# A change to a kernel

A Trainium2 kernel in raw Bass. Each change is traced through the code before it is run; then its result is given, and at the end why.

## The inputs

From the reference program:

~~~python
D_MODEL = 2048
BATCH = 1
SEQ = 256
DEPTH = 2
N_MIXERS = 4
WIDTH = D_MODEL
EPS = 1e-6
CONV_WIDTH = 31
HG_HEAD_DIM = 128
HG_HEADS = WIDTH // HG_HEAD_DIM
HG_CHUNK = 64
DA_HEAD_DIM = 128
DA_HEADS = WIDTH // (2 * DA_HEAD_DIM)
DA_V_DIM = 2 * DA_HEAD_DIM
ROPE_THETA = 500000.0
ROPE_DIM = DA_HEAD_DIM // 4
Q_BLOCK = 128
FN_GROUPS = 8
FN_GROUP_DIM = WIDTH // FN_GROUPS
N_CONV = len(range(0, DEPTH, N_MIXERS))
N_HGRN = len(range(1, DEPTH, N_MIXERS))
N_DIFF = len(range(2, DEPTH, N_MIXERS))
N_FNET = len(range(3, DEPTH, N_MIXERS))
DEPTH_2 = 1
MEM_LEN = 256
NEG = -1e30
BIG = 1e30
NSA_HEADS = 8
NSA_KV_HEADS = 2
NSA_GROUP = NSA_HEADS // NSA_KV_HEADS
NSA_DK = 128
NSA_DV = 128
CMP_LEN = 32
CMP_STRIDE = 16
CMP_HIDDEN = 256
SEL_BLOCK = 64
SEL_TOP = 16
WINDOW = 512
NSA_QBLOCK = 64
GLA_HEADS = 4
GLA_DK = 128
GLA_DV = 256
GLA_GATE_RANK = 16
GLA_GATE_NORM = 16.0
GLA_CHUNK = 64
D_MIX = NSA_HEADS * NSA_DV + GLA_HEADS * GLA_DV
MEM_HEADS = 4
MEM_DH = 128
def setup_inputs(seed=0):
    out = dict(first_inputs(seed))
    for name, value in second_inputs(seed + 1).items():
        if name != "x":
            out[name + "_2"] = value
    return out
def setup_inputs(seed=0):
    import zlib
    import numpy as np
    out = dict(_drawn_inputs(seed))
    spreads = {}
    factors = {'conv_norm': 3.038,
     'conv_ln_g': 3.765,
     'conv_ln_b': 4.4,
     'hgrn_o_norm': 4.997,
     'b_nsa_gate_2': 3.002,
     'g_q_2': 3.324,
     'g_kc_2': 8.0,
     'g_ks_2': 6.338,
     'g_kw_2': 6.245,
     'g_nsa_out_2': 3.0,
     'b_gk_2': 4.192,
     'g_gla_out_2': 3.59,
     'g_cross_2': 8.0,
     'g_mem_2': 8.0,
     'g_cq_2': 8.0,
     'g_ck_2': 8.0,
     'g_ffn_2': 8.0}
    for name, (base, spread) in spreads.items():
        noise = np.random.default_rng([zlib.crc32(name.encode()), seed]).standard_normal(out[name].shape)
        drawn = base * np.exp(spread * noise) if base else spread * noise
        out[name] = jnp.asarray(drawn.astype(out[name].dtype))
    for name, factor in factors.items():
        out[name] = (out[name] * factor).astype(out[name].dtype)
    return out
~~~

## The kernel

This version passes the check below. Parts that the changes do not touch are left out, as marked.

~~~python
from contextlib import ExitStack
import concourse.bass as bass
from concourse import mybir
import numpy as np
import math
F32 = mybir.dt.float32
F32R = mybir.dt.float32r
ACT = mybir.ActivationFunctionType
ALU = mybir.AluOpType
AX_X = mybir.AxisListType.X
P = 128
T = 256
D = 2048
KT = D // P
GRP = 4
CW = KT * P
TAPS = 31
# ... lines 18 to 21 left out
NG = 2
EPS = 1e-6
BIG = 1e30
N_CMP, CMP_LEN, CMP_STRIDE = 15, 32, 16
# ... lines 26 to 29 left out
C_CONV = 0
# ... lines 31 to 34 left out
C_MIXB = C_MIXA + 21
C_MEM = C_MIXB + 32
C_MIXO = C_MEM + 8
C_CQ = C_MIXO + KT
C_CO = C_CQ + MEMH
C_FF = C_CO + 4
FF_PARTS = [16, 16, 12]
C_END = C_FF + sum(2 * n + KT for n in FF_PARTS)
MIXA = ["kc0", "kc1", "vc0", "vc1", "K0", "ks0", "K1", "ks1", "K2", "vs0", "K3", "vs1",
        "V0", "kw0", "V1", "kw1", "V2", "vw0", "V3", "vw1", "gate"]
R_CONV = 0
# ... lines 46 to 49 left out
R_MIXB = R_MIXA + 13
R_MEM = R_MIXB + 32
R_MIXO = R_MEM + 8
R_CQ = R_MIXO + KT
R_FF = R_CQ + MEMH
H_CONV, H_CONVY, H_HG, H_HGY, H_MIX, H_MEM, H_MIXY, H_CROSS, H_CO, H_FF = [4 * n for n in range(9)] + [33]
# ... lines 56 to 59 left out
           ("g_ck", 1), ("g_ffn", 16), ("pe_k", 32), ("pe_v", 32), ("ck2", 256), ("cv2", 256), ("gk2", 512)]
V_AT, n_ = {}, 0
for name_, w_ in V_NAMES:
# ... lines 63 to 75 stand in the diff
        c[:, K_AT[name]:K_AT[name] + a.shape[1]] = a
    p = np.arange(P)
    t = np.arange(T)
    put("ident", np.eye(P))
    put("ones", np.ones((P, P)))
    put("keep", np.tile(np.concatenate([(t % CH != 0), (t % CH != CH - 1)]).astype(float), (P, 1)))
# ... lines 82 to 95 left out
        c[:, K_AT["distc"] + 16 * tile:K_AT["distc"] + 16 * tile + N_CMP] = dc
    put("slope", np.tile(2.0 ** (-np.arange(1, 9)), (P, 1)))
# ... lines 98 to 101 left out
class At:
    def __init__(self, a, b=0, i=0):
        self.a, self.b, self.i = a, b, i
    def __add__(self, n):
        return At(self.a + n, self.b, self.i)
    def __sub__(self, n):
        return At(self.a - n, self.b, self.i)
    def times(self, n):
        return At(self.a * n, self.b * n, self.i)
    def slot(self, m):
        assert self.b % m == 0 or isinstance(self.i, int)
        return (self.a + (self.b * self.i if isinstance(self.i, int) else 0)) % m
    def turn(self, m):
        if isinstance(self.i, int):
            return At((self.a + self.b * self.i) // m)
        return At(self.a // m, self.b // m, self.i)
    @property
    def v(self):
        if self.b == 0:
            return self.a
        return self.i * self.b + self.a
def wait(eng, sem, at):
    v = at.v if isinstance(at, At) else at
    if isinstance(v, int) and v <= 0:
        return
    eng.wait_ge(sem, v)
class Steps:
    def __init__(self, eng, sem, per=0, i=0, base=0):
        self.eng, self.sem, self.per, self.i, self.base, self.n = eng, sem, per, i, base, 0
    def done(self, ins):
        ins.then_inc(self.sem, 1)
        self.n += 1
        return self.n
    def wait(self, n):
        wait(self.eng, self.sem, At(self.base + n, self.per, self.i))
    def link(self, ins):
        self.wait(self.done(ins))
    def end(self):
        assert not self.per or self.n == self.per, (self.n, self.per)
def build(nc, x_in, mem_in, stream, vectors, constants, out):
    with ExitStack() as ctx:
        def sb(name, shape, dt=F32):
# ... lines 144 to 152 stand in the diff
        VEC = sb("VEC", [P, V_COLS])
        CON = sb("CON", [P, K_COLS])
        SQ = sb("SQ", [P, 2, T])
        LR = sb("LR", [P, T])
        RR = sb("RR", [P, T])
        class Layout:
            def __init__(self, at):
                self.at = at
            def __call__(self, name, shape, dt=F32):
                t = nc.alloc_sbuf_tensor_at(name, shape, dt, offset=self.at)
                size = 4
                for s in shape[1:]:
                    size *= s
                self.at += -(-size // 32) * 32
                assert self.at <= nc.sbuf_usable_end, (name, self.at)
# ... lines 168 to 193 stand in the diff
            w = dict(K_NAMES)[name]
            return CON[:, K_AT[name] + a:K_AT[name] + (w if b is None else b)]
        def vec(name, a=0, rows=P):
            if isinstance(a, At):
                a = a.v
            if isinstance(a, int):
                return VEC[0:rows, V_AT[name] + a:V_AT[name] + a + 1]
            return VEC[0:rows, bass.ds(a + V_AT[name], 1)]
        def tile(buf, at):
            return buf[:, at.v if isinstance(at, At) else at, :]
        IDENT, ONES, EPSC = con("ident"), con("ones"), con("eps")
# ... lines 205 to 233 stand in the diff
            return G[:, r.slot(NG), 0:T]
        n_sq, n_ss, n_ln, n_rr, n_hn, n_hh = (sem(f"n_{s}") for s in ("sq", "ss", "ln", "rr", "hn", "hh"))
        class Norm:
# ... lines 237 to 241 left out
            def sq(self, k):
                return k + KT * self.n
# ... lines 244 to 246 left out
                return self.n - (self.n > 3)
            def root(self, act):
                act.wait_ge(n_ss, self.sq(KT))
# ... lines 250 to 256 stand in the diff
                    if g < KT // GRP:
                        if g >= 2:
                            dve.wait_ge(h_ready, self.fill + g - 1)
                        for k in range(GRP):
                            ft = g * GRP + k
                            ins = nc.vector.scalar_tensor_tensor(
                                HN[:, g % 2, k, :], X[:, ft, :], vec(self.gain, ft), RR[:], ALU.mult, ALU.mult)
# ... lines 264 to 281 stand in the diff
        def sum_square(pe, n, ft):
            wait(pe, n_sq, ft + n.sq(1))
            f = ft.v
            nc.tensor.matmul(A[n.bank][:, 0:T], ONES, SQ[:, ft.slot(2), :], start=(isinstance(f, int) and f == 0),
                             stop=(isinstance(f, int) and f == KT - 1), skip_group_check=True).then_inc(n_ss, 1)
        class Project:
            def __init__(self, c0, r0, n, fill, kt=KT, operand=None, ready=0):
                self.c0, self.r0, self.n, self.fill, self.kt = c0, r0, n, fill, kt
                self.operand, self.ready = operand, ready
                self.ends = int(c0 + KT == C_END)
            def pe(self, pe):
                if self.operand:
                    pe.wait_ge(ff_lo, self.ready)
# ... lines 295 to 302 stand in the diff
                with pe.Fori(1, 4) as i:
                    tiles(i, False)
                if self.n:
                    sum_square(pe, self.n, At(KT - 1))
            def act(self, act):
                def tiles(i):
                    for j in range(4):
                        r, ft = At(self.r0 + j, 4, i), At(j, 4, i)
                        split_hi(act, At(self.c0 + j + 2, 4, i))
                        if self.n:
                            taken(act, r)
                            wait(act, n_ss, ft + self.n.sq(-1))
                            nc.scalar.activation(SQ[:, ft.slot(2), :], tile(X, ft), ACT.Square).then_inc(n_sq, 1)
# ... lines 316 to 320 left out
            def dve(self, dve):
                def tiles(i):
                    for j in range(4):
                        c, r, ft = At(self.c0 + j, 4, i), At(self.r0 + j, 4, i), At(j, 4, i)
                        split_lo(dve, c + 2)
                        wait(dve, mm_done, c + 1)
                        nc.vector.tensor_tensor(tile(X, ft), tile(X, ft), gres(r), ALU.add).then_inc(g_free[r.slot(NG)], 1)
                with dve.Fori(0, 4 - self.ends) as i:
# ... lines 329 to 345 stand in the diff
            with pe.Fori(1, 4) as i:
                tiles(i, False)
            conv_sums(pe, At(KT - 1))
        def conv_sums(pe, ft):
            f = ft.v if isinstance(ft.v, int) else 1
            wait(pe, cv_done, ft + 1)
            nc.tensor.matmul(A[4][:, 0:T], ONES, tile(CV, ft), start=(f == 0), stop=(f == KT - 1), skip_group_check=True)
            wait(pe, cv_sq, ft + 1)
            nc.tensor.matmul(A[3][:, 0:T], ONES, SC[:, ft.slot(2), :], start=(f == 0), stop=(f == KT - 1),
                             skip_group_check=True).then_inc(cv_sums, 1)
        def conv_act(act):
            def square(ft):
# ... lines 358 to 374 stand in the diff
            tiles(0, True)
            with act.Fori(1, 4) as i:
                tiles(i, False)
            square(At(KT - 1))
            act.wait_ge(cv_mu, 4)
            nc.scalar.activation(LR[:], VA[:], ACT.Ln, bias=EPSC).then_inc(cv_ln, 1)
            act.wait_ge(cv_ln, 1)
            nc.scalar.activation(RR[:], LR[:], ACT.Exp, scale=-0.5).then_inc(cv_rr, 1)
            for g in range(KT // GRP):
                for k in range(GRP):
                    ft = g * GRP + k
# ... lines 386 to 427 stand in the diff
            dve.wait_ge(cv_sums, KT)
            nc.vector.tensor_scalar(MU[:], A[4][:, 0:T], 1.0 / D, None, ALU.mult).then_inc(cv_mu, 1)
            dve.wait_ge(cv_mu, 1)
            nc.vector.tensor_tensor(MM[:], MU[:], MU[:], ALU.mult).then_inc(cv_mu, 1)
            dve.wait_ge(cv_mu, 2)
# ... lines 433 to 451 stand in the diff
        OMN = at("OMN", [P, 2, HEADS])
        SA = at("SA", [P, 2, T])
        LF = at("LF", [P, 2, T])
        BC = at("BC", [P, 2, T])
        DB = at("DB", [P, 2, T])
        EQ = at("EQ", [P, 2, T])
        EK = at("EK", [P, 2, T])
# ... lines 459 to 461 left out
        KD = at("KD", [P, 2, T])
        VF = at("VF", [P, T])
        VT = at("VT", [P, 2, P])
        KX = at("KX", [P, 2, 2, P])
        SM = at("SM", [P, 2, 2, P])
        ST = at("ST", [P, 2, 3, P])
        SD = at("SD", [P, 2, P])
        SP_ = at("SP_", [P, 2, 3, P])
# ... lines 470 to 488 left out
        def head_chunk(h, m):
            return h.times(5) + (C_HG + m)
        def head_result(h, m):
            return h.times(5) + (R_HG + m)
        def hgrn_pe(pe):
# ... lines 494 to 521 left out
            def turn(h):
# ... lines 523 to 534 left out
                for d in range(2):
                    for tt in range(2):
                        n = 2 * d + tt
# ... lines 538 to 548 stand in the diff
                gemm(pe, head_chunk(h, 3), head_result(h, 3))
                if p:
                    sums(p)
# ... lines 552 to 561 stand in the diff
            sums(last)
        def hgrn_act(act):
            def gate(p):
                r = head_result(p, 4)
                wait(act, mm_done, head_chunk(p, 4) + 1)
# ... lines 567 to 645 left out
                nc.vector.scalar_tensor_tensor(SM[:].rearrange("p d t m -> p (d t m)"), A[0][:], BIG, con("tri"),
                                               ALU.min, ALU.mult).then_inc(hg_sm, 1)
# ... lines 648 to 751 left out
        at = Layout(AFTER_HN)
# ... lines 753 to 772 left out
        CF = at("CF", [P, 2, 3])
        HS = at("HS", [P, 2, 2, 2 * N_CMP])
        at = Layout(nc.sbuf_usable_end // 32 * 32 - 2 * T * 4)
        AL = at("AL", [P, T])
        RM = at("RM", [P, T])
        at = Layout(OTH_AT)
        BLH = at("BLH", [P, 2, CMP_LEN, 2 * N_CMP], F32R)
        BLL = at("BLL", [P, 2, CMP_LEN, 2 * N_CMP], F32R)
# ... lines 781 to 784 left out
        at = Layout(AFTER_HN)
        VF4 = at("VF4", [P, 4, T])
        GF = at("GF", [P, T])
        at = Layout(WORK)
        PB = at("PB", [P, 2, 528])
# ... lines 790 to 802 left out
        def mixa_result(name):
            return At(R_MIXA + results.index(name))
# ... lines 805 to 812 stand in the diff
                    wait(pe, mx_bl, 2 * kv + 2)
                    for pos in range(8):
# ... lines 815 to 823 stand in the diff
                if name == "V0":
                    pe.wait_ge(mx_hs, 2)
                    for m in range(2):
                        mm = nc.tensor.matmul(A[4][:, 0:2 * N_CMP], vecs("ck2", m * P, P), HS[:, 0, m, :], start=(m == 0), stop=(m == 1))
                    mm.then_inc(mx_c2, 1)
                if name == "V2":
                    pe.wait_ge(mx_ksq, 1)
                    nc.tensor.matmul(A[4][:, 0:2 * N_CMP], ONES, KCR[:, 1, :], start=True, stop=True).then_inc(mx_kss, 1)
                    for n4 in range(4):
                        pe.wait_ge(mx_ksq, 2 + n4)
                        mm = nc.tensor.matmul(A[n4 // 2][:, (n4 % 2) * T:(n4 % 2 + 1) * T], ONES, SQ[:, n4 % 2, :],
                                              start=True, stop=True).then_inc(mx_kss, 1)
            pe.wait_ge(mx_hs, 4)
            for head in range(2):
                for m in range(2):
                    mm = nc.tensor.matmul(A[5][0:N_CMP, head * P:(head + 1) * P], HS[:, 1, m, head * N_CMP:(head + 1) * N_CMP],
# ... lines 840 to 938 left out
            nc.vector.tensor_scalar(GT[:, 0, 0:24:3], GT[:, 0, 0:24:3], con("rowok"), None, ALU.mult).then_inc(mx_gt, 1)
# ... lines 940 to 961 left out
            def turn(p):
                wait(pe, ns_p, p + 1)
                wait(pe, ns_pta, p)
                wait(pe, ns_ptd, p)
                for b in range(2):
                    nc.tensor.transpose(A[2 + b][:, 0:P], PB[:, 0, b * P:(b + 1) * P], IDENT)
                    for tt in range(2):
                        nc.tensor.transpose(A[2 + b][:, (1 + tt) * P:(2 + tt) * P], PB[:, 1, b * T + tt * P:b * T + (tt + 1) * P], IDENT)
                    tr = nc.tensor.transpose(A[2 + b][0:N_CMP, 3 * P:4 * P], PB[:, b, 512:512 + N_CMP], IDENT)
                tr.then_inc(ns_tr, 1)
# ... lines 972 to 1000 left out
            def head(j, p, kvh, kvp):
                gemm(pe, mixb_chunk(j, 0), mixb_result(j, 0))
                if p:
                    turn(p)
                gemm(pe, mixb_chunk(j, 1), mixb_result(j, 1))
                if p:
                    values(p, kvp)
                sum_q(j)
                gemm(pe, mixb_chunk(j, 2), mixb_result(j, 2))
                if p:
                    sum_o(p, j + 1)
                scores(j, kvh)
                gemm(pe, mixb_chunk(j, 3), mixb_result(j, 3))
# ... lines 1014 to 1103 left out
                    k = st.done(nc.vector.scalar_tensor_tensor(PB[:, tt, 512:512 + N_CMP], con("distc", 16 * tt, 16 * tt + N_CMP), slope,
                                                               A[0][:, T + 16 * tt:T + 16 * tt + N_CMP], ALU.mult, ALU.add))
# ... lines 1106 to 1149 left out
        at = Layout(AFTER_OTH)
# ... lines 1151 to 1178 left out
        def gla_pe(pe):
# ... lines 1180 to 1184 left out
            def turn(h):
                wait(pe, gl_qt, h + 1)
                wait(pe, gl_rr, h - 1)
                for tt in range(2):
                    w = slice(tt * P, (tt + 1) * P)
                    nc.tensor.transpose(A[1][:, w], GKD[:, w], IDENT)
                    for m in range(2):
                        tr = nc.tensor.transpose(A[2][:, (2 * tt + m) * P:(2 * tt + m + 1) * P], OTH[:, 8 + 2 * h + m, w], IDENT)
                tr.then_inc(gl_tr, 1)
                for tt in range(2):
                    w = slice(tt * P, (tt + 1) * P)
                    mm = nc.tensor.matmul(A[0][:, w], GKD[:, w], GQT[:, h % 2, w], start=True, stop=True)
                mm.then_inc(gl_s, 1)
# ... lines 1198 to 1206 left out
            def output(h):
# ... lines 1208 to 1210 left out
                for m in range(2):
# ... lines 1212 to 1216 left out
                    mm = nc.tensor.matmul(o, GVT[:, 1, m, :], GSM[:, 1, :], start=False, stop=True)
                mm.then_inc(gl_o, 1)
            def sums(h):
                wait(pe, gl_sq, h + 1)
                wait(pe, gl_kx, min(h + 2, MEMH))
                for m in range(2):
                    mm = nc.tensor.matmul(A[1][:, T:2 * T], ONES, SQ[:, m, :], start=(m == 0), stop=(m == 1))
                mm.then_inc(gl_ss, 1)
# ... lines 1225 to 1237 stand in the diff
            output(MEMH - 1)
            sums(MEMH - 1)
            for h in range(MEMH):
# ... lines 1241 to 1243 left out
                nc.tensor.matmul(A[h // 2][:, (h % 2) * T:(h % 2 + 1) * T], ONES, SQ[:, h % 2, :], start=True, stop=True).then_inc(mk_ss, 1)
# ... lines 1245 to 1332 left out
                nc.vector.tensor_tensor_scan(GB[:], con("keep", 0, T), GA[:], 0.0, ALU.mult, ALU.add).then_inc(gl_sc, 1)
# ... lines 1334 to 1351 left out
                    ins = nc.vector.scalar_tensor_tensor(GSM[:, tt, w], A[0][:, w], BIG, con("tri", tt * P, (tt + 1) * P), ALU.min, ALU.mult)
# ... lines 1353 to 1425 left out
        at = Layout(AFTER_HN)
        QX = at("QX", [P, MEMH, T])
        LX = at("LX", [P, MEMH, T])
        at = Layout(AFTER_OTH)
        PX = at("PX", [P, 2, 2, T])
        PXT = at("PXT", [P, 2, 2, T])
        MX2 = at("MX2", [P, 2, 2])
        NX = at("NX", [P, 2, 2])
        SX = at("SX", [P, 2, 2])
        RX = at("RX", [P, 2, 2])
# ... lines 1436 to 1438 left out
        def cross_pe(pe):
# ... lines 1440 to 1445 left out
            def turn(h):
                wait(pe, cr_p, h + 1)
                wait(pe, cr_pt, h - 1)
                for tt in range(2):
                    for mt in range(2):
                        tr = nc.tensor.transpose(A[4 + h % 2][:, mt * T + tt * P:mt * T + (tt + 1) * P], PX[:, h % 2, tt, mt * P:(mt + 1) * P], IDENT)
                tr.then_inc(cr_tr, 1)
            def values(h):
                wait(pe, cr_pt, h + 1)
                for mt in range(2):
                    mm = nc.tensor.matmul(A[h // 2][:, (h % 2) * T:(h % 2 + 1) * T], CVT[:, h, mt, :], PXT[:, h % 2, mt, :],
                                          start=(mt == 0), stop=(mt == 1))
                mm.then_inc(cr_o, 1)
            def sums(h):
# ... lines 1460 to 1466 stand in the diff
            pe.wait_ge(mk_ck, MEMH)
            scores(0)
# ... lines 1469 to 1474 left out
            for cc in range(4):
                c = At(C_CO + cc)
                wait(pe, lo_ready, c + 1)
                if cc == 0:
                    pe.wait_ge(h_ready, H_CO + 1)
                wait(pe, cr_x, 2 * (cc - 1))
                for f in range(4):
# ... lines 1482 to 1490 stand in the diff
                        sum_square(pe, norm_ff, At(4 * (cc - 1) + f))
            for f in range(4):
# ... lines 1493 to 1564 left out
        at = Layout(AFTER_HN)
# ... lines 1566 to 1570 left out
        class Part:
# ... lines 1572 to 1574 left out
            def loops(self, eng, pair):
                for j in range(2):
                    pair(At(j), j == 0)
                with eng.Fori(1, self.n // 2) as i:
                    for j in range(2):
# ... lines 1580 to 1587 stand in the diff
                def high(k):
                    taken(act, k.times(2) + (self.r + 1))
                    nc.scalar.activation(tile(FHI, k), FT[:, k.slot(2), :], ACT.Copy).then_inc(ff_hi, 1)
                def pair(k, first):
# ... lines 1592 to 1604 left out
                def gated(k):
                    c, r, g = k.times(2) + self.c, k.times(2) + self.r, k + self.f0
                    taken(dve, r)
                    wait(dve, mm_done, c + 2)
                    wait(dve, ff_lo, g - 1)
                    nc.vector.tensor_tensor(FT[:, k.slot(2), :], SF[:, k.slot(2), :], gres(r + 1), ALU.mult).then_inc(g_free[(r + 1).slot(NG)], 1)
# ... lines 1611 to 1626 left out
        parts, f0, c0, r0 = [], 0, C_FF, R_FF
        for n in FF_PARTS:
            parts.append(Part(n, f0, c0, r0))
            f0, c0, r0 = f0 + n, c0 + 2 * n + KT, r0 + 2 * n + KT
        R_END = r0
# ... lines 1632 to 1660 stand in the diff
            mixb_pe(pe)
            gla_pe(pe)
            mix_out.pe(pe)
            cross_pe(pe)
            for part in parts:
# ... lines 1666 to 1681 stand in the diff
            norm_mix.high(act)
            mixa_act(act)
# ... lines 1684 to 1690 left out
            norm_ff.high(act)
            for part in parts:
# ... lines 1693 to 1704 stand in the diff
            norm_mix.scale(dve)
            mixa_dve(dve)
# ... lines 1707 to 1719 left out
    def tiles(w, k=KT):
        w = np.asarray(w)
        f = w.shape[1] // P
        out = np.zeros((f, P, KT, P), np.float32)
        out[:, :, :k] = w.reshape(k, P, f, P).transpose(2, 1, 0, 3)
        return out.reshape(f, P, CW)
# ... lines 1726 to 1735 left out
    at = np.cumsum([0, 1024, 256, 256, 256, 256, 256, 256, 24, 512, 512, 1024, 16, 1024])
# ... lines 1737 to 1761 left out
    c, f0 = C_FF, 0
# ... lines 1763 to 1776 left out
    for name, src in [("conv_norm", "conv_norm"), ("dw_b", "conv_dw_b"), ("ln_g", "conv_ln_g"),
                      ("ln_b", "conv_ln_b"), ("hgrn_norm", "hgrn_norm"), ("o_norm", "hgrn_o_norm"),
                      ("g_mix", "g_mix_2"), ("g_q", "g_q_2"), ("g_kc", "g_kc_2"), ("g_ks", "g_ks_2"),
                      ("g_kw", "g_kw_2"), ("g_nsa", "g_nsa_out_2"), ("b_gk", "b_gk_2"),
                      ("g_gla", "g_gla_out_2"), ("g_cross", "g_cross_2"), ("g_mem", "g_mem_2"),
                      ("g_cq", "g_cq_2"), ("g_ck", "g_ck_2"), ("g_ffn", "g_ffn_2")]:
# ... lines 1783 to 1809 left out
~~~

## The check

Each version is built for the chip and then run in the instruction-level simulator with its race detector on. The run must end, and the outputs must be finite and agree with the reference within bounds. A version can fail by a data race, a semaphore race, a deadlock, NaN or inf, wrong values, a read of memory that it has not written, or a refusal by the build. The simulator fills memory that was never written with NaN and refuses most reads of bytes that still belong to an earlier tile. The race detector takes semaphore waits and drains, with what follows from them, as order. Queue order serves between TensorE's matmuls and transposes, except in the row-tile case below; on another engine it does not order a compute instruction's write after an earlier compute instruction's read, whatever the distance. It also counts as data races, when nothing orders them, two engines on one PSUM bank and 32-partition quadrant, reads included; two matmuls from different row tiles of one tiling mode into one bank and quadrant; and two Pool instructions in which different Q7 cores both read or both write the same 16 partitions, the cores being counted from each operand's start partition. A wait on an engine's compute instruction covers its earlier compute instructions. Most reads of SBUF or PSUM bytes last written under another tensor's name are refused, padding included.

## Change 1, to the kernel above

~~~diff
--- before.py
+++ after.py
@@ -63,13 +63,15 @@
     V_AT[name_] = n_
     n_ += w_
 V_COLS = n_
-K_NAMES = [("ident", 128), ("ones", 128), ("keep", 2 * T), ("tri", 4 * P), ("dist1", 2 * T),
-           ("dist0", T), ("distc", 2 * 16), ("slope", 8), ("rowok", 1), ("eps", 1), ("lnsc", 1)]
+K_NAMES = [("ones", 128), ("eps", 1), ("ident", 128), ("keep", 2 * T), ("tri", 4 * P), ("dist1", 2 * T),
+           ("dist0", T), ("distc", 2 * 16), ("slope", 8), ("rowok", 1), ("lnsc", 1)]
 K_AT, n_ = {}, 0
 for name_, w_ in K_NAMES:
     K_AT[name_] = n_
     n_ += w_
 K_COLS = n_
+K_FIRST = K_AT["ident"]
+V_FIRST = V_AT["hgrn_norm"]
 def make_constants():
     c = np.zeros((P, K_COLS), np.float32)
     def put(name, a):
@@ -144,9 +146,8 @@
             return ctx.enter_context(nc.sbuf_tensor(name, shape, dt))
         def sem(name):
             return ctx.enter_context(nc.semaphore(name))
-        RAW = sb("RAW", [P, 2, CW])
-        HI = sb("HI", [P, 4, CW], F32R)
-        LO = sb("LO", [P, 4, CW], F32R)
+        RING = 4
+        HI = sb("HI", [P, RING, CW], F32R)
         X = sb("X", [P, KT, T])
         HH = sb("HH", [P, KT, T], F32R)
         HL = sb("HL", [P, KT, T], F32R)
@@ -168,26 +169,35 @@
                 return t
         WORK = -(-nc.sbuf_base // 32) * 32
         at = Layout(WORK)
+        RAW = at("RAW", [P, RING, CW])
+        at = Layout(WORK)
+        LO = at("LO", [P, RING, CW], F32R)
+        WORK = at.at
+        at = Layout(WORK)
         HN = at("HN", [P, 2, GRP, T])
         AFTER_HN = at.at
         CV = at("CV", [P, KT, T])
         SZ = at("SZ", [P, KT, T])
         VP = at("VP", [P, 2, T + 2 * PAD])
         SG = at("SG", [P, 2, T])
-        CA = at("CA", [P, 2, T])
+        CA = at("CA", [P, 6, T])
+        DW = at("DW", [P, 2, 4])
         SC = at("SC", [P, 2, T])
         MU = at("MU", [P, T])
         MM = at("MM", [P, T])
         VA = at("VA", [P, T])
         G = ctx.enter_context(nc.psum_tensor("G", [P, NG, 512], F32))
         A = [ctx.enter_context(nc.psum_tensor(f"A{n}", [P, 512], F32)) for n in range(6)]
-        raw_ready = [sem(f"raw_ready{s}") for s in range(2)]
+        raw_ready = [sem(f"raw_ready{s}") for s in range(RING)]
         hi_ready = sem("hi_ready")
         lo_ready = sem("lo_ready")
         mm_done = sem("mm_done")
         g_free = [sem(f"g_free{s}") for s in range(NG)]
         h_ready = sem("h_ready")
         s_in = sem("s_in")
+        s_x = [sem(f"s_x{g}") for g in range(KT // GRP)]
+        s_vec = sem("s_vec")
+        s_rest = sem("s_rest")
         s_mem = sem("s_mem")
         s_out = sem("s_out")
         def con(name, a=0, b=None):
@@ -205,29 +215,43 @@
         def split_hi(act, c):
             if isinstance(c.v, int) and c.v >= C_END:
                 return
-            act.wait_ge(raw_ready[c.slot(2)], (c.turn(2) + 1).times(16).v)
+            act.wait_ge(raw_ready[c.slot(RING)], (c.turn(RING) + 1).times(16).v)
             wait(act, mm_done, c - 3)
-            nc.scalar.activation(HI[:, c.slot(4), :], RAW[:, c.slot(2), :], ACT.Copy).then_inc(hi_ready, 1)
+            nc.scalar.activation(HI[:, c.slot(RING), :], RAW[:, c.slot(RING), :], ACT.Copy).then_inc(hi_ready, 1)
         def split_lo(dve, c):
             if isinstance(c.v, int) and c.v >= C_END:
                 return
             wait(dve, hi_ready, c + 1)
-            nc.vector.tensor_tensor(LO[:, c.slot(4), :], RAW[:, c.slot(2), :],
-                                    HI[:, c.slot(4), :].bitcast(F32), ALU.subtract).then_inc(lo_ready, 1)
-        def gemm(pe, c, r, h=None, kt=KT, operand=None):
+            nc.vector.tensor_tensor(LO[:, c.slot(RING), :], RAW[:, c.slot(RING), :],
+                                    HI[:, c.slot(RING), :].bitcast(F32), ALU.subtract).then_inc(lo_ready, 1)
+        def gemm(pe, c, r, kt=KT, operand=None):
             wait(pe, lo_ready, c + 1)
             wait(pe, g_free[r.slot(NG)], r.turn(NG))
             res = G[:, r.slot(NG), 0:T]
             high, low = operand or (HH, HL)
             for k in range(kt):
-                if h is not None and k % GRP == 0:
-                    pe.wait_ge(h_ready, h + k // GRP + 1)
                 w = slice(k * P, (k + 1) * P)
-                wh, wl = HI[:, c.slot(4), w], LO[:, c.slot(4), w]
+                wh, wl = HI[:, c.slot(RING), w], LO[:, c.slot(RING), w]
                 nc.tensor.matmul(res, wh, high[:, k, :], start=(k == 0), stop=False)
                 nc.tensor.matmul(res, wh, low[:, k, :], start=False, stop=False)
                 mm = nc.tensor.matmul(res, wl, high[:, k, :], start=False, stop=(k == kt - 1))
             mm.then_inc(mm_done, 1)
+        def gemm_two(pe, c, r, h):
+            wait(pe, lo_ready, c + 2)
+            for m in range(2):
+                wait(pe, g_free[(r + m).slot(NG)], (r + m).turn(NG))
+            for g in range(KT // GRP):
+                pe.wait_ge(h_ready, h + g + 1)
+                for m in range(2):
+                    res = G[:, (r + m).slot(NG), 0:T]
+                    for k in range(g * GRP, (g + 1) * GRP):
+                        w = slice(k * P, (k + 1) * P)
+                        wh, wl = HI[:, (c + m).slot(RING), w], LO[:, (c + m).slot(RING), w]
+                        nc.tensor.matmul(res, wh, HH[:, k, :], start=(k == 0), stop=False)
+                        nc.tensor.matmul(res, wh, HL[:, k, :], start=False, stop=False)
+                        mm = nc.tensor.matmul(res, wl, HH[:, k, :], start=False, stop=(k == KT - 1))
+                    if g == KT // GRP - 1:
+                        mm.then_inc(mm_done, 1)
         def taken(eng, r):
             wait(eng, g_free[r.slot(NG)], r.turn(NG) + 1)
         def gres(r):
@@ -250,7 +274,7 @@
                 nc.scalar.activation(LR[:], A[self.bank][:, 0:T], ACT.Ln, bias=EPSC, scale=1.0 / D).then_inc(n_ln, 1)
                 act.wait_ge(n_ln, self.roots() + 1)
                 nc.scalar.activation(RR[:], LR[:], ACT.Exp, scale=-0.5).then_inc(n_rr, 1)
-            def scale(self, dve):
+            def scale(self, dve, between=None):
                 dve.wait_ge(n_rr, self.roots() + 1)
                 wait(dve, mm_done, self.last + 1)
                 for g in range(KT // GRP + 1):
@@ -264,18 +288,29 @@
                         ins.then_inc(n_hn, 1)
                     if g >= 1:
                         lo_part(dve, n_hh, HN[:, (g - 1) % 2], g - 1, self.hn(0))
-            def high(self, act):
+                    if g == 1 and between:
+                        between()
+            def high(self, act, between=None):
                 for g in range(KT // GRP):
                     act.wait_ge(n_hn, self.hn(g + 1))
                     nc.scalar.activation(HH[:, g * GRP:(g + 1) * GRP, :], HN[:, g % 2], ACT.Copy).then_inc(n_hh, 1)
+                    if g == 1 and between:
+                        between()
         def lo_part(dve, hh, src, g, before=0):
             dve.wait_ge(hh, before + g + 1)
             nc.vector.tensor_tensor(HL[:, g * GRP:(g + 1) * GRP, :], src,
                                     HH[:, g * GRP:(g + 1) * GRP, :].bitcast(F32), ALU.subtract).then_inc(h_ready, 1)
-        def squares_all(act, n):
+        def squares_first(act, n):
+            for g in range(KT // GRP):
+                act.wait_ge(s_x[g], 16)
+                wait(act, n_ss, n.sq(GRP * (g - 1)))
+                nc.scalar.activation(HN[:, g % 2], X[:, g * GRP:(g + 1) * GRP, :], ACT.Square).then_inc(n_sq, GRP)
+        def sums_first(pe, n):
+            pe.wait_ge(s_in, 16)
             for ft in range(KT):
-                wait(act, n_ss, n.sq(ft - 1))
-                nc.scalar.activation(SQ[:, ft % 2, :], X[:, ft, :], ACT.Square).then_inc(n_sq, 1)
+                pe.wait_ge(n_sq, n.sq(GRP * (ft // GRP + 1)))
+                nc.tensor.matmul(A[n.bank][:, 0:T], ONES, HN[:, (ft // GRP) % 2, ft % GRP, :], start=(ft == 0),
+                                 stop=(ft == KT - 1)).then_inc(n_ss, 1)
         def sums_all(pe, n):
             for ft in range(KT):
                 sum_square(pe, n, At(ft))
@@ -295,8 +330,11 @@
                 def tiles(i, first):
                     for j in range(4):
                         ft = At(j, 4, i)
-                        gemm(pe, At(self.c0 + j, 4, i), At(self.r0 + j, 4, i),
-                             self.fill if first and j == 0 else None, self.kt, self.operand)
+                        if first and j < 2 and self.fill is not None:
+                            if j == 0:
+                                gemm_two(pe, At(self.c0), At(self.r0), self.fill)
+                        else:
+                            gemm(pe, At(self.c0 + j, 4, i), At(self.r0 + j, 4, i), self.kt, self.operand)
                         if self.n and not (first and j == 0):
                             sum_square(pe, self.n, ft - 1)
                 tiles(0, True)
@@ -329,17 +367,23 @@
                     tiles(i)
                 if self.ends:
                     tiles(3)
-        cv_tap, cv_done, cv_sq, cv_sums, cv_ln, cv_rr, cv_mu, cv_t, cv_act, cv_hh, cv_pad = (
-            sem(f"cv_{s}") for s in ("tap", "done", "sq", "sums", "ln", "rr", "mu", "t", "act", "hh", "pad"))
+        cv_tap, cv_done, cv_sq, cv_sums, cv_ln, cv_rr, cv_mu, cv_t, cv_act, cv_hh, cv_pad, cv_tap0, cv_dw = (
+            sem(f"cv_{s}") for s in ("tap", "done", "sq", "sums", "ln", "rr", "mu", "t", "act", "hh", "pad", "tap0", "dw"))
         norm_conv = Norm("conv_norm", H_CONV, -1, 5)
         norm_hg = Norm("hgrn_norm", H_HG, C_HG - 1, 5)
         conv_out = Project(C_CONVO, R_CONVO, norm_hg, H_CONVY)
+        SUMS = 3
+        def tap_sum(ft, n):
+            return CA[:, SUMS * ft.slot(2) + n, :]
         def conv_pe(pe):
             def tiles(i, first):
                 for j in range(4):
                     for m in range(3):
                         n = 3 * j + m
-                        gemm(pe, At(C_CONV + n, 12, i), At(R_CONV + n, 12, i), H_CONV if first and n == 0 else None)
+                        if not (first and n < 2):
+                            gemm(pe, At(C_CONV + n, 12, i), At(R_CONV + n, 12, i))
+                        elif n == 0:
+                            gemm_two(pe, At(C_CONV), At(R_CONV), H_CONV)
                     if not (first and j == 0):
                         conv_sums(pe, At(j - 1, 4, i))
             tiles(0, True)
@@ -358,17 +402,32 @@
                 wait(act, cv_done, ft + 1)
                 wait(act, cv_sums, ft - 1)
                 nc.scalar.activation(SC[:, ft.slot(2), :], tile(CV, ft), ACT.Square).then_inc(cv_sq, 1)
-            def tiles(i, first):
+            def first_taps(ft, r):
+                wait(act, cv_dw, ft + 1)
+                taken(act, r + 1)
+                wait(act, cv_done, ft - 1)
+                for k in range(SUMS):
+                    ins = nc.scalar.activation(tap_sum(ft, k), VP[:, ft.slot(2), k:k + T], ACT.Identity,
+                                               bias=DW[:, ft.slot(2), SUMS:] if k == 0 else 0.0, scale=DW[:, ft.slot(2), k:k + 1])
+                ins.then_inc(cv_tap0, 1)
+            def tiles(i, peeled):
                 for j in range(4):
                     ft, c, r = At(j, 4, i), At(C_CONV + 3 * j, 12, i), At(R_CONV + 3 * j, 12, i)
                     split_hi(act, c + 2)
+                    wait(act, cv_tap0, ft - 1)
                     wait(act, mm_done, c + 1)
-                    if not (first and j < 2):
+                    if not (peeled and j < 2):
                         taken(act, r - 5)
                     nc.scalar.activation(SG[:, ft.slot(2), :], gres(r), ACT.Sigmoid).then_inc(g_free[r.slot(NG)], 1)
+                    first = ft.times(TAPS).v
+                    first = slice(V_AT["dw"] + first, V_AT["dw"] + first + SUMS) if isinstance(first, int) else bass.ds(
+                        first + V_AT["dw"], SUMS)
+                    nc.scalar.activation(DW[:, ft.slot(2), 0:SUMS], VEC[:, first], ACT.Copy)
+                    nc.scalar.activation(DW[:, ft.slot(2), SUMS:], vec("dw_b", ft), ACT.Copy).then_inc(cv_dw, 1)
                     split_hi(act, c + 3)
+                    first_taps(ft, r)
                     split_hi(act, c + 4)
-                    if not (first and j == 0):
+                    if not (peeled and j == 0):
                         square(ft - 1)
                     wait(act, mm_done, c + 3)
                     nc.scalar.activation(tile(SZ, ft), gres(r + 2), ACT.Silu).then_inc(g_free[(r + 2).slot(NG)], 1)
@@ -386,42 +445,39 @@
                     act.wait_ge(cv_t, 2 * g + 2)
                     ins = nc.scalar.activation(CV[:, ft, :], CV[:, ft, :], ACT.Silu, bias=vec("ln_b", ft), scale=vec("ln_g", ft))
                 ins.then_inc(cv_act, 1)
-            for g in range(KT // GRP):
                 act.wait_ge(cv_pad, 3 + g)
                 nc.scalar.activation(HH[:, g * GRP:(g + 1) * GRP, :], CV[:, g * GRP:(g + 1) * GRP, :], ACT.Copy).then_inc(cv_hh, 1)
         def conv_dve(dve):
             nc.vector.memset(VP[:, :, 0:PAD], 0.0).then_inc(cv_pad, 1)
             nc.vector.memset(VP[:, :, PAD + T:], 0.0).then_inc(cv_pad, 1)
             dve.wait_ge(cv_pad, 2)
-            def tap(ft, k, acc, first):
+            def tap(ft, k, acc):
                 src = VP[:, ft.slot(2), k:k + T]
                 w = vec("dw", ft.times(TAPS) + k)
-                if first:
-                    return nc.vector.tensor_scalar(acc, src, w, vec("dw_b", ft) if k == 0 else None, ALU.mult,
-                                                   ALU.add if k == 0 else ALU.bypass)
                 return nc.vector.scalar_tensor_tensor(acc, src, w, acc, ALU.mult, ALU.add)
             def tiles(i):
-                st = Steps(dve, cv_tap, 4 * TAPS, i)
+                st = Steps(dve, cv_tap, 4 * (TAPS - 2), i)
                 for j in range(4):
                     ft, c, r = At(j, 4, i), At(C_CONV + 3 * j, 12, i), At(R_CONV + 3 * j, 12, i)
-                    accs = [tile(CV, ft), CA[:, ft.slot(2), :]]
+                    accs = [tap_sum(ft, n) for n in range(SUMS)]
                     def taps(a, b):
                         for k in range(a, b):
-                            if k >= 2:
-                                st.wait(st.n - 1)
-                            st.done(tap(ft, k, accs[k % 2], k < 2))
+                            if k >= 2 * SUMS:
+                                st.wait(st.n - SUMS + 1)
+                            st.done(tap(ft, k, accs[k % SUMS]))
                     split_lo(dve, c + 2)
-                    split_lo(dve, c + 3)
                     taken(dve, r)
                     wait(dve, mm_done, c + 2)
                     nc.vector.tensor_tensor(VP[:, ft.slot(2), PAD:PAD + T], gres(r + 1), SG[:, ft.slot(2), :],
                                             ALU.mult).then_inc(g_free[(r + 1).slot(NG)], 1)
-                    taken(dve, r + 1)
-                    taps(0, 16)
+                    split_lo(dve, c + 3)
+                    wait(dve, cv_tap0, ft + 1)
+                    taps(SUMS, 16)
                     split_lo(dve, c + 4)
                     taps(16, TAPS)
                     st.wait(st.n)
-                    nc.vector.tensor_tensor(tile(CV, ft), tile(CV, ft), CA[:, ft.slot(2), :], ALU.add).then_inc(cv_done, 1)
+                    st.link(nc.vector.tensor_tensor(accs[1], accs[1], accs[2], ALU.add))
+                    nc.vector.tensor_tensor(tile(CV, ft), accs[0], accs[1], ALU.add).then_inc(cv_done, 1)
                 st.end()
             with dve.Fori(0, 4) as i:
                 tiles(i)
@@ -433,19 +489,30 @@
             nc.vector.scalar_tensor_tensor(VA[:], A[3][:, 0:T], 1.0 / D, MM[:], ALU.mult, ALU.subtract).then_inc(cv_mu, 1)
             dve.wait_ge(cv_mu, 3)
             nc.vector.tensor_scalar(VA[:], VA[:], 0.0, None, ALU.max).then_inc(cv_mu, 1)
-            dve.wait_ge(cv_rr, 1)
             def wide(v):
                 return v.unsqueeze(1).broadcast_to([P, GRP, T])
-            for g in range(KT // GRP):
-                grp = CV[:, g * GRP:(g + 1) * GRP, :]
-                nc.vector.tensor_tensor(grp, grp, wide(MU[:]), ALU.subtract).then_inc(cv_t, 1)
+            def group(g):
+                return CV[:, g * GRP:(g + 1) * GRP, :]
+            def centre(g):
+                nc.vector.tensor_tensor(group(g), group(g), wide(MU[:]), ALU.subtract).then_inc(cv_t, 1)
+            def normalise(g):
                 dve.wait_ge(cv_t, 2 * g + 1)
-                nc.vector.tensor_tensor(grp, grp, wide(RR[:]), ALU.mult).then_inc(cv_t, 1)
-            for g in range(KT // GRP):
-                grp = CV[:, g * GRP:(g + 1) * GRP, :]
+                nc.vector.tensor_tensor(group(g), group(g), wide(RR[:]), ALU.mult).then_inc(cv_t, 1)
+            def gated(g):
                 dve.wait_ge(cv_act, g + 1)
-                nc.vector.tensor_tensor(grp, grp, SZ[:, g * GRP:(g + 1) * GRP, :], ALU.mult).then_inc(cv_pad, 1)
-                lo_part(dve, cv_hh, grp, g)
+                nc.vector.tensor_tensor(group(g), group(g), SZ[:, g * GRP:(g + 1) * GRP, :], ALU.mult).then_inc(cv_pad, 1)
+            last = KT // GRP - 1
+            centre(0)
+            dve.wait_ge(cv_rr, 1)
+            normalise(0)
+            centre(1)
+            for g in range(last + 1):
+                if g < last:
+                    normalise(g + 1)
+                gated(g)
+                if g + 2 <= last:
+                    centre(g + 2)
+                lo_part(dve, cv_hh, group(g), g)
         at = Layout(AFTER_HN)
         Y = at("Y", [P, KT, T])
         OML = at("OML", [P, 2, HEADS])
@@ -538,11 +605,13 @@
                         w = slice(tt * P, (tt + 1) * P)
                         mm = nc.tensor.matmul(A[0][:, n * P:(n + 1) * P], KD[:, d, w], QT[:, d, w], start=True, stop=True)
                 mm.then_inc(hg_s, 1)
-            def head(h, p, fill):
-                gemm(pe, head_chunk(h, 0), head_result(h, 0), fill)
+            def head(h, p):
                 if p:
+                    gemm(pe, head_chunk(h, 0), head_result(h, 0))
                     kv(p)
-                gemm(pe, head_chunk(h, 1), head_result(h, 1))
+                    gemm(pe, head_chunk(h, 1), head_result(h, 1))
+                else:
+                    gemm_two(pe, head_chunk(h, 0), head_result(h, 0), H_HG)
                 gemm(pe, head_chunk(h, 2), head_result(h, 2))
                 if p:
                     output(p)
@@ -552,10 +621,10 @@
                 gemm(pe, head_chunk(h, 4), head_result(h, 4))
                 turn(h)
             for j in range(4):
-                head(At(j), At(j - 1) if j else None, None if j else H_HG)
+                head(At(j), At(j - 1) if j else None)
             with pe.Fori(1, 4) as i:
                 for j in range(4):
-                    head(At(j, 4, i), At(j - 1, 4, i), None)
+                    head(At(j, 4, i), At(j - 1, 4, i))
             last = At(HEADS - 1)
             kv(last)
             output(last)
@@ -805,8 +874,12 @@
         def mixa_pe(pe):
             for n, name in enumerate(MIXA):
                 c = At(C_MIXA + n)
-                if name[0] not in "KV":
-                    gemm(pe, c, mixa_result(name), None if n else H_MIX)
+                if n == 0:
+                    gemm_two(pe, c, mixa_result(name), H_MIX)
+                elif n == 1:
+                    pass
+                elif name[0] not in "KV":
+                    gemm(pe, c, mixa_result(name))
                 else:
                     kv, part = "KV".index(name[0]), int(name[1])
                     wait(pe, lo_ready, c + 1)
@@ -815,9 +888,9 @@
                         for m in range(2):
                             w = slice((2 * pos + m) * P, (2 * pos + m + 1) * P)
                             res, l = A[2 * kv + m][:, 0:2 * N_CMP], 8 * part + pos
-                            nc.tensor.matmul(res, HI[:, c.slot(4), w], BLH[:, kv, l, :], start=(l == 0), stop=False)
-                            nc.tensor.matmul(res, HI[:, c.slot(4), w], BLL[:, kv, l, :], start=False, stop=False)
-                            mm = nc.tensor.matmul(res, LO[:, c.slot(4), w], BLH[:, kv, l, :], start=False, stop=(l == CMP_LEN - 1))
+                            nc.tensor.matmul(res, HI[:, c.slot(RING), w], BLH[:, kv, l, :], start=(l == 0), stop=False)
+                            nc.tensor.matmul(res, HI[:, c.slot(RING), w], BLL[:, kv, l, :], start=False, stop=False)
+                            mm = nc.tensor.matmul(res, LO[:, c.slot(RING), w], BLH[:, kv, l, :], start=False, stop=(l == CMP_LEN - 1))
                     mm.then_inc(mm_done, 1)
                 if name == "kc1":
                     sums_all(pe, norm_mem)
@@ -1225,13 +1298,17 @@
             pe.wait_ge(ns_lo, 8)
             gate(0)
             for h in range(MEMH):
-                gemm(pe, At(C_MEM + 2 * h), At(R_MEM + 2 * h), None if h else H_MEM)
+                if h:
+                    gemm(pe, At(C_MEM + 2 * h), At(R_MEM + 2 * h))
+                else:
+                    gemm_two(pe, At(C_MEM), At(R_MEM), H_MEM)
                 if h:
                     output(h - 1)
                 turn(h)
                 if h:
                     sums(h - 1)
-                gemm(pe, At(C_MEM + 2 * h + 1), At(R_MEM + 2 * h + 1))
+                if h:
+                    gemm(pe, At(C_MEM + 2 * h + 1), At(R_MEM + 2 * h + 1))
                 kv(h)
                 if h + 1 < MEMH:
                     gate(h + 1)
@@ -1460,7 +1537,10 @@
                 wait(pe, cr_sq, h + 1)
                 nc.tensor.matmul(A[h // 2][:, (h % 2) * T:(h % 2 + 1) * T], ONES, SQ[:, h % 2, :], start=True, stop=True).then_inc(cr_ss, 1)
             for h in range(MEMH):
-                gemm(pe, At(C_CQ + h), At(R_CQ + h), None if h else H_CROSS)
+                if h == 0:
+                    gemm_two(pe, At(C_CQ), At(R_CQ), H_CROSS)
+                elif h >= 2:
+                    gemm(pe, At(C_CQ + h), At(R_CQ + h))
                 if h:
                     sums(h - 1)
             sums(MEMH - 1)
@@ -1482,9 +1562,9 @@
                     res = A[2 + 2 * (cc % 2) + f // 2][:, (f % 2) * T:(f % 2 + 1) * T]
                     for k in range(4):
                         w = slice((f * 4 + k) * P, (f * 4 + k + 1) * P)
-                        nc.tensor.matmul(res, HI[:, c.slot(4), w], HH[:, k, :], start=(k == 0), stop=False)
-                        nc.tensor.matmul(res, HI[:, c.slot(4), w], HL[:, k, :], start=False, stop=False)
-                        mm = nc.tensor.matmul(res, LO[:, c.slot(4), w], HH[:, k, :], start=False, stop=(k == 3))
+                        nc.tensor.matmul(res, HI[:, c.slot(RING), w], HH[:, k, :], start=(k == 0), stop=False)
+                        nc.tensor.matmul(res, HI[:, c.slot(RING), w], HL[:, k, :], start=False, stop=False)
+                        mm = nc.tensor.matmul(res, LO[:, c.slot(RING), w], HH[:, k, :], start=False, stop=(k == 3))
                 mm.then_inc(mm_done, 1)
                 if cc:
                     for f in range(4):
@@ -1580,8 +1660,12 @@
                         pair(At(j, 2, i), False)
             def pe(self, pe):
                 def pair(k, first):
-                    for m in range(2):
-                        gemm(pe, k.times(2) + (self.c + m), k.times(2) + (self.r + m), H_FF if first and self.f0 == 0 and m == 0 else None)
+                    c, r = k.times(2) + self.c, k.times(2) + self.r
+                    if first and self.f0 == 0:
+                        gemm_two(pe, c, r, H_FF)
+                    else:
+                        gemm(pe, c, r)
+                        gemm(pe, c + 1, r + 1)
                 self.loops(pe, pair)
                 self.down.pe(pe)
             def act(self, act):
@@ -1632,29 +1716,33 @@
         block = ctx.enter_context(nc.Block())
         @block.sync
         def _(sp):
-            sp.dma_start(CON[:], constants).then_inc(s_in, 16)
-            sp.dma_start(VEC[:], vectors).then_inc(s_in, 16)
-            sp.dma_start(X[:], x_in).then_inc(s_in, 16)
-            for s in range(2):
+            sp.dma_start(CON[:, 0:K_FIRST], constants[:, 0:K_FIRST]).then_inc(s_in, 16)
+            for g in range(0, KT, GRP):
+                sp.dma_start(X[:, g:g + GRP, :], x_in[:, g:g + GRP, :]).then_inc(s_x[g // GRP], 16)
+            sp.dma_start(VEC[:, 0:V_FIRST], vectors[:, 0:V_FIRST]).then_inc(s_vec, 16)
+            for s in range(RING):
                 sp.dma_start(RAW[:, s, :], stream[s]).then_inc(raw_ready[s], 16)
-            with sp.Fori(1, C_END // 2) as i:
-                for s in range(2):
-                    c = At(s, 2, i)
-                    wait(sp, lo_ready, c - 1)
+            sp.dma_start(CON[:, K_FIRST:], constants[:, K_FIRST:]).then_inc(s_rest, 16)
+            sp.dma_start(VEC[:, V_FIRST:], vectors[:, V_FIRST:]).then_inc(s_rest, 16)
+            with sp.Fori(1, C_END // RING) as i:
+                for s in range(RING):
+                    c = At(s, RING, i)
+                    wait(sp, mm_done, c - (RING - 1))
                     sp.dma_start(RAW[:, s, :], stream[c.v]).then_inc(raw_ready[s], 16)
-            if C_END % 2:
-                sp.wait_ge(lo_ready, C_END - 2)
-                sp.dma_start(RAW[:, 0, :], stream[C_END - 1]).then_inc(raw_ready[0], 16)
-            taken(sp, At(R_END - 1))
-            taken(sp, At(R_END - 2))
-            sp.dma_start(out, X[:]).then_inc(s_out, 16)
-            sp.wait_ge(s_out, 16)
+            for c in range(C_END // RING * RING, C_END):
+                sp.wait_ge(mm_done, c - (RING - 1))
+                sp.dma_start(RAW[:, c % RING, :], stream[c]).then_inc(raw_ready[c % RING], 16)
+            for g in range(0, KT, GRP):
+                taken(sp, At(R_END - KT + g + GRP - 1))
+                taken(sp, At(R_END - KT + g + GRP - 2))
+                sp.dma_start(out[:, g:g + GRP, :], X[:, g:g + GRP, :]).then_inc(s_out, 16)
+            sp.wait_ge(s_out, 16 * (KT // GRP))
         @block.tensor
         def _(pe):
-            pe.wait_ge(s_in, 48)
-            sums_all(pe, norm_conv)
+            sums_first(pe, norm_conv)
             conv_pe(pe)
             conv_out.pe(pe)
+            pe.wait_ge(s_rest, 32)
             hgrn_pe(pe)
             hgrn_out.pe(pe)
             mixa_pe(pe)
@@ -1666,16 +1754,16 @@
                 part.pe(pe)
         @block.scalar
         def _(act):
-            act.wait_ge(s_in, 48)
-            squares_all(act, norm_conv)
+            squares_first(act, norm_conv)
+            act.wait_ge(s_in, 16)
             norm_conv.root(act)
-            for c in range(2):
-                split_hi(act, At(c))
-            norm_conv.high(act)
+            split_hi(act, At(0))
+            norm_conv.high(act, lambda: split_hi(act, At(1)))
             conv_act(act)
             conv_out.act(act)
             norm_hg.root(act)
             norm_hg.high(act)
+            act.wait_ge(s_rest, 32)
             hgrn_act(act)
             hgrn_out.act(act)
             norm_mix.root(act)
@@ -1693,12 +1781,13 @@
                 part.act(act)
         @block.vector
         def _(dve):
-            dve.wait_ge(s_in, 48)
-            for c in range(2):
-                split_lo(dve, At(c))
-            norm_conv.scale(dve)
+            dve.wait_ge(s_vec, 16)
+            for x in s_x:
+                dve.wait_ge(x, 16)
+            norm_conv.scale(dve, lambda: [split_lo(dve, At(c)) for c in range(2)])
             conv_dve(dve)
             conv_out.dve(dve)
+            dve.wait_ge(s_rest, 32)
             norm_hg.scale(dve)
             hgrn_dve(dve)
             hgrn_out.dve(dve)
~~~

### Trace

1. The hunks in order.
- `K_NAMES` puts ones and eps first; `K_FIRST` and `V_FIRST` split the two constant loads.
- RAW grows to 4 slots and shares bytes with LO; WORK moves past them. CA gets 6 rows, DW is new, and raw_ready gets 4 semaphores. New: `s_x`, `s_vec`, `s_rest`.
- `split_hi`, `split_lo` and `gemm` use RING; `gemm_two` interleaves two chunks over both G banks.
- `scale` and `high` take a `between`; `squares_first` and `sums_first` stage squares in HN.
- Project, hgrn, mixa, memory, cross and FF call `gemm_two` first.
- Conv: ScalarE computes taps 0 to 2, VectorE uses three sums, and the final normalisation is pipelined.
- sp: split loads, ring refill on mm_done, four output stores. Engine prologues wait on the new semaphores.

2. RAW over LO. `RAW = at(...)` and `LO = at(...)` both start at the old WORK, 4 slots of 8 KiB each. Can a read find the other name's bytes? For chunk c, the DMA writes RAW slot c%4, ScalarE reads RAW, and VectorE waits `hi_ready, c + 1`, reads RAW and writes LO at identical addresses. PE reads LO after `lo_ready`. The next DMA into the slot waits `mm_done, c - (RING - 1)`: chunk 4 waits for 1, so chunk 0 is finished; chunk 9 waits for 6, so chunk 5 is finished. Every read therefore follows a write under its own name, and the overlap inside the subtract is exact, element on element.

3. Ring counts. The wait is `(c.turn(RING) + 1).times(16)`: chunk 0 needs 16 on raw_ready[0], chunk 4 needs 32. One DMA per slot is in flight, which meets the Trainium skill's DMA page warning about sharing a semaphore among DMAs in flight. `slot(4)` and `turn(4)` need b divisible by 4: conv 12, Project 4, hgrn 20, FF 2·2 = 4. All divide. The tail loop covers the C_END remainder with the same threshold.

4. Prologue constants. PE waits `s_in, 16` before reading ONES; the X groups reach it through n_sq. ScalarE waits `s_in` before EPSC. VectorE waits s_vec and every s_x. Does ScalarE read dw or ln_g without waiting for s_vec? It passes n_hn in `high` first, which VectorE posts after s_vec. IDENT and the remaining constants are read after `s_rest, 32`, and VectorE waits that before `norm_hg.scale`, which uses hgrn_norm. The V_NAMES order is only partly printed; the later name list puts dw_b, ln_g and ln_b before hgrn_norm.

5. `squares_first`. Group 2 rewrites HN[0] after n_ss reaches sq(4) = 4, so group 0's four sums are done; group 3 waits for 8. PE waits n_sq 4, 8, 12, 16. `then_inc(n_sq, GRP)` adds 4 from one ScalarE instruction. The Trainium skill says compute semaphores step by 1; whether an increment of 4 is refused is not shown by the code. All posts come from one engine and the total is 16, matching later norms. This stays a residual risk. `norm_conv.scale` overwrites HN only after n_rr, which follows all sixteen sums.

6. First splits. VectorE's `between` at g == 1 runs split_lo(0) and split_lo(1), needing hi_ready 2. ScalarE supplies split_hi(0) before `high` and split_hi(1) after group 1, and group 1's n_hn is posted before the VectorE wait. No cycle forms. HL groups 1 to 3 follow, and PE's `gemm_two` takes them as they arrive.

7. `gemm_two`. G rows 0 and 1 are 512 fp32 each, one 2 KiB bank apiece, so the first matmul of one group does not clear the other's bits. mm_done rises c, then c+1, at the last group. It needs lo_ready c+2. Project splits c0+j+2, so its last tile supplies the next stage's first two chunks: conv_out for hgrn, hgrn_out for mixa, mix_out for cross. For memory and FF the preceding split lines are left out. g_free for r+1 needs only the release of r−1, from the stage before. mixa's n == 1 passes, yet its `sums_all(pe, norm_mem)` still follows. Memory's second gemm moves earlier and `turn(0)`, `kv(0)` remain.

8. Conv taps, tile ft. ScalarE waits cv_tap0 ft−1 before overwriting DW[ft%2], so reads from ft−2 have finished. The unsignalled first DW copy is covered by the second's cv_dw, and first_taps waits ft+1. CA slot reuse waits cv_done ft−1, covering tile ft−2's final add. VP is read after taken(r+1), posted by VectorE's VP write, itself after the pad memsets. VectorE rewrites the VP slot at ft+2, long after its `cv_tap0, ft + 1` wait and `st.wait(st.n)`. Bias and scale are `[P,1]` SBUF pointers, legal on ScalarE.

9. Tap counts. Taps 3 to 30 make 28, plus one link makes 29 = TAPS−2; per trip 116. At k = 6, st.n = 3 and the wait is 1, tap 3's count. At k = 30, st.n = 27 and the wait is 25, tap 27's. In tile 1, k = 6 has st.n = 32 and waits 30, again tap 3. The final adds wait for all taps and then the link.

10. Could conv deadlock? ScalarE issues split_hi(c+3) before first_taps; VectorE does the VP multiply before split_lo(c+3) and waits cv_tap0 afterwards. For c = 3 the chain is split_hi(5), mm_done 4, SG, split_hi(6), then taken on r+1, which VectorE posts needing mm_done 5 and lo 6 only. It advances.

11. Final normalisation. cv_t order is centre0 = 1, normalise0 = 2, centre1 = 3, normalise1 = 4, centre2 = 5, normalise2 = 6, centre3 = 7, normalise3 = 8. ScalarE waits 2, 4, 6, 8; normalise waits 1, 3, 5, 7. gated(g) waits cv_act g+1 and posts cv_pad 3+g, which ScalarE awaits before the HH copy. `centre(0)` precedes cv_rr but follows cv_sums KT, so the squares and PE reads of CV have ended.

12. Output. For g = 0, the waits on results R_END−13 and R_END−14 cover both parities of the four adds; the last group waits R_END−1 and R_END−2. Four stores reach 64.

13. SBUF shrinks: RAW's separate 16 KiB disappears against 4 KiB more CA and a small DW.

14. The riskiest access is LO over RAW, closed by `wait(sp, mm_done, c - (RING - 1))` together with the hi_ready wait. What remains open is the increment of 4 and unprinted split lookahead before memory and FF; neither gives a printed failure. The forecast is a pass.

Verdict before the run: it passes the check (chance of passing: 77 in 100).

### Result

The version passed the check.

## Why change 1 passed

A near version was refused by the build:

~~~text
ValueError: only gpsimd can initiate dmas that cast (dtypes that differ, or float32r to float32r), but attempted to cast in_=AP(tensor=DRamTensorHandle(name='stream_dram', shape=VecI64([381, 128, 2048]), dtype=dt.float32r, base_partition=0, manual_sbuf_range=None, manual_base_name=None, donated_from=None), offset=0, ap=[[2048, 128], [1, 2048]], const_val=None, runtime_checks=(), dep_tracking_offset=None) to out=AP(tensor=SBTensorHandle(name='LO', shape=VecI64([128, 4, 2048]), dtype=dt.float32r, base_partition=0, manual_sbuf_range=None, manual_base_name=None, donated_from=None), offset=0, ap=[[8192, 128], [1, 2048]], const_val=None, runtime_checks=(), dep_tracking_offset=None)
[cut]
~~~

From that version to this one:

~~~diff
--- before.py
+++ after.py
@@ -149,6 +149,4 @@
         RING = 4
         HI = sb("HI", [P, RING, CW], F32R)
-        LO = sb("LO", [P, RING, CW], F32R)
-        RAW = LO.bitcast(F32)
         X = sb("X", [P, KT, T])
         HH = sb("HH", [P, KT, T], F32R)
@@ -171,4 +169,9 @@
                 return t
         WORK = -(-nc.sbuf_base // 32) * 32
+        at = Layout(WORK)
+        RAW = at("RAW", [P, RING, CW])
+        at = Layout(WORK)
+        LO = at("LO", [P, RING, CW], F32R)
+        WORK = at.at
         at = Layout(WORK)
         HN = at("HN", [P, 2, GRP, T])
@@ -1719,5 +1722,5 @@
             sp.dma_start(VEC[:, 0:V_FIRST], vectors[:, 0:V_FIRST]).then_inc(s_vec, 16)
             for s in range(RING):
-                sp.dma_start(LO[:, s, :], stream[s].bitcast(F32R)).then_inc(raw_ready[s], 16)
+                sp.dma_start(RAW[:, s, :], stream[s]).then_inc(raw_ready[s], 16)
             sp.dma_start(CON[:, K_FIRST:], constants[:, K_FIRST:]).then_inc(s_rest, 16)
             sp.dma_start(VEC[:, V_FIRST:], vectors[:, V_FIRST:]).then_inc(s_rest, 16)
@@ -1726,8 +1729,8 @@
                     c = At(s, RING, i)
                     wait(sp, mm_done, c - (RING - 1))
-                    sp.dma_start(LO[:, s, :], stream[c.v].bitcast(F32R)).then_inc(raw_ready[s], 16)
+                    sp.dma_start(RAW[:, s, :], stream[c.v]).then_inc(raw_ready[s], 16)
             for c in range(C_END // RING * RING, C_END):
                 sp.wait_ge(mm_done, c - (RING - 1))
-                sp.dma_start(LO[:, c % RING, :], stream[c].bitcast(F32R)).then_inc(raw_ready[c % RING], 16)
+                sp.dma_start(RAW[:, c % RING, :], stream[c]).then_inc(raw_ready[c % RING], 16)
             for g in range(0, KT, GRP):
                 taken(sp, At(R_END - KT + g + GRP - 1))
~~~

The easiest place to break was the shared ring, where one span of SBUF is the DMA target for the raw chunk and then holds the float32r low part.

The passing version gives that span two names at one address. `RAW = at("RAW", [P, RING, CW])` takes the default F32, and `LO = at("LO", [P, RING, CW], F32R)` restarts at the same WORK. Thus `sp.dma_start(RAW[:, s, :], stream[s])` has an F32 destination and no bitcast.

The near version wrote `sp.dma_start(LO[:, s, :], stream[s].bitcast(F32R))`. Its message names `stream_dram` and `LO`, both `dt.float32r`, and says that only gpsimd may initiate a cast, "float32r to float32r" included. The DMA page agrees: a float32r destination always casts, and a cast needs the gpsimd path. It was refused at the build, so it shows nothing about timing.

Two names bring a second duty, since bytes read under RAW must last have been written under RAW. `wait(sp, mm_done, c - (RING - 1))` holds each refill until PE has finished with the old LO chunk: chunk 4 waits for 1. `raw_ready` then gates ScalarE, and `hi_ready` gates the VectorE subtract that replaces RAW by LO at identical addresses. The pass was in the simulator; a chip run is not run.

The trace in hindsight. Step 2 decided the ordering half of the ring. No step compared the dtypes of the ring DMA, which is what the near version's message turns on.

Step 7, "its last tile supplies the next stage's first two chunks", is false: tile 14 splits c0+16 and tile 15 splits c0+17, so the last two tiles do.

Step 10, "needing mm_done 5 and lo 6 only", is false: the multiply also follows `taken(dve, r)`, released by ScalarE's SG instruction, which is issued earlier, so the conclusion stands.

Step 8, "Bias and scale are `[P,1]` SBUF pointers", is true of every scale but of the bias at k = 0 only: the code passes 0.0 as bias for k = 1 and 2. Nothing in the verdict turns on it.

The pass settles, for build and simulator, the increment of 4 in step 5, the V_NAMES split of step 4, and the unprinted lookahead before memory and FF in step 7. Steps 4 and 7 rested there on left-out lines.

To carry over. When a DMA target is made to share bytes with a float32r tensor, check the dtype that the DMA itself names: issued from SP it must not be float32r; the passing version names a float32 tensor of its own. Then check that each refill waits for the last reader of the other name.
